# A change to a kernel

A Trainium2 kernel in raw Bass. Each change is traced through the code before it is run; then its result is given, and at the end why.

## The inputs

From the reference program:

~~~python
D_MODEL = 1024
BATCH = 1
SEQ = 256
DEPTH = 1
HEAD_DIM = 128
DSA_HEADS = 4
MOBA_HEADS = 4
IDX_HEADS = 8
IDX_DIM = 64
DSA_TOPK_MAX = 256
MOBA_BLOCK = 256
MOBA_TOPK = 3
D_FF = -(-8 * D_MODEL // 768) * 256
ROPE_THETA = 10000.0
EPS = 1e-6
NEG = -1e30
DSA_Q_BLOCK = 128
MOBA_Q_BLOCK = 32
DSA_W = DSA_HEADS * HEAD_DIM
MOBA_W = MOBA_HEADS * HEAD_DIM
IN_SIZES = (DSA_W, DSA_W, DSA_W, IDX_HEADS * IDX_DIM, IDX_DIM, IDX_HEADS,
            MOBA_W, MOBA_W, MOBA_W, D_MODEL, D_MODEL)
IN_W = sum(IN_SIZES)
N_MOD = 6
DEPTH_2 = 2
N_A_LAYERS = DEPTH_2 // 2
N_B_LAYERS = DEPTH_2 - N_A_LAYERS
D_FF_2 = 2816
CONV_WIDTH = 3
N_HEADS = 16
HEAD_DIM_2 = D_MODEL // N_HEADS
N_KV_GROUPS = 4
HEADS_PER_GROUP = N_HEADS // N_KV_GROUPS
CMP_BLOCK = 32
CMP_STRIDE = 16
CMP_HIDDEN = 4 * HEAD_DIM_2
SEL_BLOCK = 64
N_SELECT = 16
WINDOW = 512
N_BRANCH = 3
N_KV_SLOTS = 6
QUERY_CHUNK = 32
FORCE_SCORE = 1e9
MASK_SCORE = -1e30
_drawn_inputs = setup_inputs
def setup_inputs(seed=0):
    out = dict(first_inputs(seed))
    for name, value in second_inputs(seed + 1).items():
        if name != "x":
            out[name + "_2"] = value
    return out
def setup_inputs(seed=0):
    import zlib
    import numpy as np
    out = dict(_drawn_inputs(seed))
    spreads = {}
    factors = {'g_mix_norm': 3.996,
     'g_ffn_norm': 2.802,
     'g_q_dsa': 8.0,
     'g_k_dsa': 8.0,
     'g_q_moba': 8.0,
     'g_k_moba': 8.0,
     'ffn_norm_2': 4.331,
     'kv_norm_2': 8.0,
     'cmp_pos_2': 3.219,
     'cmp_b1_2': 61.434,
     'k_norm_2': 8.0,
     'q_norm_2': 8.0}
    for name, (base, spread) in spreads.items():
        noise = np.random.default_rng([zlib.crc32(name.encode()), seed]).standard_normal(out[name].shape)
        drawn = base * np.exp(spread * noise) if base else spread * noise
        out[name] = __import__('jax').numpy.asarray(drawn.astype(out[name].dtype))
    for name, factor in factors.items():
        out[name] = (out[name] * factor).astype(out[name].dtype)
    return out
~~~

## The kernel

This version passes the check below. Parts that the changes do not touch are left out, as marked.

~~~python
from contextlib import ExitStack
import numpy as np
import concourse.bass as bass
from concourse import mybir
ALU = mybir.AluOpType
ACT = mybir.ActivationFunctionType
F32 = mybir.dt.float32
F32R = mybir.dt.float32r
BF16 = mybir.dt.bfloat16
AX = mybir.AxisListType
P = 128
T = 256
TT = T // P
D = 1024
KT = D // P
FF = 2816
GC = 256
NJ = FF // GC
UNIT = 2048
RING = 3
EARLY = 6
EARLY_MODS = (2, 0, 3)
HD = 128
NH = 4
IH, ID = 8, 64
TOPK = 64
NQ, DH, NG = 16, 64, 4
CB, CS = 32, 16
NC = (T - CB) // CS + 1
EPS = 1e-6
NEG = -1e30
TAKEN = -3e38
HI_SCALE = (IH ** -0.5) * (ID ** -0.5)
C_ID, C_SEL, C_COSH, C_SINH = 0, 128, 256, 512
C_COSI, C_SINI, C_MASK, C_CM, C_CV, C_END = 768, 896, 1024, 1280, 1312, 1344
def constant_table():
    t = np.zeros((P, C_END), np.float32)
    t[:, C_ID:C_ID + P] = np.eye(P, dtype=np.float32)
    t[0:P:32, C_SEL:C_SEL + P] = 1.0
    for dim, at_cos, at_sin in ((HD, C_COSH, C_SINH), (ID, C_COSI, C_SINI)):
        inv = np.float32(10000.0) ** (-np.arange(0, dim, 2, dtype=np.float32) / np.float32(dim))
        ang = np.arange(T, dtype=np.float32)[:, None] * inv[None, :].astype(np.float32)
        cos, sin = np.cos(ang).astype(np.float32), np.sin(ang).astype(np.float32)
        for tt in range(TT):
            rows = slice(tt * P, (tt + 1) * P)
            t[:, at_cos + tt * dim:at_cos + (tt + 1) * dim] = np.concatenate([cos[rows], cos[rows]], 1)
            t[:, at_sin + tt * dim:at_sin + (tt + 1) * dim] = np.concatenate([-sin[rows], sin[rows]], 1)
    q, k = np.arange(P)[:, None], np.arange(P)[None, :]
    t[:, C_MASK + P:C_MASK + 2 * P] = np.where(k <= q, 0.0, NEG)
    end = np.arange(NC) * CS + CB - 1
    for tt in range(TT):
        ok = end[None, :] <= (np.arange(P) + tt * P)[:, None]
        t[:, C_CM + tt * 16:C_CM + tt * 16 + NC] = np.where(ok, 0.0, -NEG)
        t[:, C_CV + tt * 16:C_CV + tt * 16 + NC] = ok
    return t
NSA_STEPS = [(g, qt) for g in range(NG) for qt in range(TT)]
def nsa_units(step):
    return [(br, kt) for br in range(2) for kt in range(NSA_STEPS[step][1] + 1)]
def make_plan():
    plan, units = [], []
    def add(kind, **a):
        item = dict(a, kind=kind)
        plan.append(item)
        return item
    def lin(stage, chunk, parts, before_evac=()):
        for part in range(parts):
            add("lin", stage=stage, chunk=chunk, part=part, parts=parts, unit=len(units))
            units.append((stage, chunk, part))
        plan.extend(before_evac)
        add("evac", stage=stage, chunk=chunk)
    def tgroup(stage, n, **a):
        return [dict(a, kind="tp", stage=stage, g=g) for g in range(n)]
    def ffn(f, stage, norm, then=None, begun=False):
        body = add("ffn", f=f, stage=stage, norm=norm, unit=len(units) - (2 if begun else 0), begun=begun)
        for j in range(NJ + 1):
            if j < NJ and not (begun and j == 0):
                units.extend([(stage, j, 0), (stage, j, 1)])
            if j > 0:
                units.append((stage + "_d", j - 1, 0))
        for q in range(4):
            if q == 3 and then:
                plan.extend(tgroup("norm", 2, norm=then))
            add("dn", of=body, q=q)
    def norm_rest(n):
        plan.extend(tgroup("norm", 4, norm=n)[2:])
        add("square")
    def begin_glu(stage, norm):
        u = len(units)
        units.extend([(stage, 0, 0), (stage, 0, 1)])
        add("gu", unit=u, sub=0)
        norm_rest(norm)
        add("gu", unit=u, sub=1)
    def lin_out(stage, then, inside=()):
        part(stage, 0, 0, 2, inside=inside)
        part(stage, 0, 1, 2)
        plan.extend(evac(stage, 0))
        add("lin", stage=stage, chunk=1, part=0, parts=2, unit=len(units))
        units.append((stage, 1, 0))
        by_token_tile(stage, 1, 1, 2, between=tgroup("norm", 2, norm=then))
    def nsa_attention():
        pairs, unit = 2 * len(NSA_STEPS), 0
        add("nsa")
        add("nq", pair=0)
        add("nmax", pair=0)
        for i in range(pairs + 4):
            if i < pairs:
                add("nexp", pair=i)
            if 1 <= i <= pairs:
                add("nscale", pair=i - 1)
            if i + 1 < pairs:
                add("nq", pair=i + 1)
                add("nmax", pair=i + 1)
            if 1 <= i < 3:
                add("cs2", tt=i - 1)
                plan.append(dict(kind="tp", stage="pc", g=0, c=i - 1, tt=i - 1))
            if i < 2:
                add("cs", tt=i)
            if i % 2 == 0 and 2 <= i <= pairs:
                step = i // 2 - 1
                for br, kt in nsa_units(step):
                    plan.append(dict(kind="tp", stage="pn", g=0, c=unit, step=step, br=br, kt=kt, last=(br, kt) == nsa_units(step)[-1]))
                    unit += 1
            if i % 2 and 3 <= i <= pairs + 1:
                add("nv", step=(i - 3) // 2)
            if i % 2 == 0 and 4 <= i <= pairs + 2:
                add("nout", step=(i - 4) // 2)
    def norm(n, plain):
        if plain:
            plan.extend(tgroup("norm", 4, norm=n))
            add("square")
        else:
            add("square")
            add("scale_x", norm=n)
            plan.extend(tgroup("normf", 4, norm=n))
    def attention(items):
        steps = []
        for i in range(len(items) + 2):
            s = []
            if i < len(items):
                s += [dict(items[i], kind="qk"), dict(items[i], kind="sm")]
            if 1 <= i <= len(items):
                s.append(dict(items[i - 1], kind="tp", stage="p", g=0))
            if i >= 2:
                s.append(dict(items[i - 2], kind="pv"))
            steps.append(s)
        return steps
    def by_token_tile(stage, chunk, number, parts, between=(), behind=(), last=False):
        u = len(units)
        units.append((stage, chunk, number))
        for tt in range(TT):
            add("lin", stage=stage, chunk=chunk, part=number, parts=parts, unit=u, sub=tt, subs=TT, by_tt=True)
            add("evac", stage=stage, chunk=chunk, tt=tt)
            if tt == 0:
                plan.extend(between)
        plan.extend(behind)
        if not last:
            add("then split", unit=u)
    def part(stage, chunk, number, parts, after=(), inside=()):
        subs = len(inside) if inside else 1
        for q in range(subs):
            add("lin", stage=stage, chunk=chunk, part=number, parts=parts, unit=len(units), sub=q, subs=subs)
            if inside:
                plan.extend(inside[q])
        units.append((stage, chunk, number))
        for a in after:
            plan.extend(a)
        add("then split", unit=len(units) - 1)
    def evac(stage, chunk=0):
        return [dict(kind="evac", stage=stage, chunk=chunk)]
    def mod(m, half):
        return [dict(kind="mod", m=m, half=half)]
    def mod_load(m):
        return mod(m, 0) + mod(m, 1)
    def mod_row(m, half):
        return [dict(kind="tp", stage="mrow", g=m, c=half)]
    def mod_rows(m):
        return mod_row(m, 0) + mod_row(m, 1)
    def mod_sum(m):
        return [dict(kind="tp", stage="mod", g=m)]
    def topk(tt, piece):
        return [dict(kind="topk", tt=tt, piece=piece)]
    def spread(steps, parts):
        n = 4 * parts
        quarters = [sum(steps[k * len(steps) // n:(k + 1) * len(steps) // n], []) for k in range(n)]
        return [quarters[4 * p_:4 * p_ + 4] for p_ in range(parts)]
    index = [[dict(kind="ix", tt=tt, pair=pr)] for tt in range(TT) for pr in range(4)]
    add("init")
    add("square")
    plan.extend(mod_load(2) + mod_load(0) + mod_rows(2) + mod_sum(2))
    add("scale_x", norm=0)
    plan.extend(mod_rows(0) + mod_sum(0))
    add("mod_a", norm=0, half=0)
    plan.extend(tgroup("normf", 4, norm=0)[:2])
    add("then split", unit=-RING)
    plan.extend(mod_load(3) + mod_load(1))
    add("lin", stage="qi", chunk=0, part=0, parts=2, unit=0, sub=0, subs=1)
    units.append(("qi", 0, 0))
    plan.extend(mod_rows(3) + mod_sum(3) + mod_rows(1) + mod_sum(1))
    add("mod_a", norm=0, half=1)
    plan.extend(tgroup("normf", 4, norm=0)[2:])
    add("then split", unit=3 - RING)
    part("qi", 0, 1, 2, [evac("qi"), mod(4, 0)])
    part("ki", 0, 0, 1, [mod_row(4, 0), evac("ki"), mod(4, 1)])
    part("qb", 0, 0, 2, [mod_row(4, 1), tgroup("ki", 1), mod(5, 0)])
    part("qb", 0, 1, 2, [mod_sum(4), tgroup("qi", 2), mod_row(5, 0), evac("qb"), mod(5, 1)])
    part("kb", 0, 0, 2, [mod_row(5, 1), mod(6, 0)])
    part("kb", 0, 1, 2, [mod_sum(5), tgroup("qb", 2), mod_row(6, 0), evac("kb"), mod(6, 1)], [index[0], [], index[1], index[2]])
    part("vb", 0, 0, 2, [mod_row(6, 1)], [index[3], [], index[4], index[5]])
    part("vb", 0, 1, 2, [mod_sum(6), tgroup("kb", 2), evac("vb")], [index[6], [], index[7], []])
    steps = attention([dict(b="moba", h=h, tt=tt) for h in range(NH) for tt in range(TT)])
    inside = spread(steps, 4)
    part("ga", 0, 0, 2, [topk(0, 0)], inside[0])
    part("ga", 0, 1, 2, [evac("ga"), topk(0, 1)], inside[1])
    part("ga", 1, 0, 2, [topk(0, 2)], inside[2])
    part("ga", 1, 1, 2, [evac("ga", 1), topk(0, 3), mod(7, 0)], inside[3])
    part("qa", 0, 0, 2, [mod_row(7, 0), mod(7, 1), topk(1, 0)])
    part("qa", 0, 1, 2, [mod_row(7, 1), evac("qa"), mod(8, 0)])
    part("ka", 0, 0, 2, [mod_sum(7), mod_row(8, 0), mod(8, 1), topk(1, 1)])
    part("ka", 0, 1, 2, [tgroup("qa", 2), mod_row(8, 1), evac("ka"), mod(9, 0)])
    part("va", 0, 0, 2, [mod_sum(8), mod_row(9, 0), mod(9, 1), topk(1, 2)])
    part("va", 0, 1, 2, [tgroup("ka", 2), mod_row(9, 1), evac("va"), topk(1, 3)])
    steps = attention([dict(b="dsa", h=h, tt=tt) for h in range(NH) for tt in range(TT)])
    inside = spread(steps, 3)
    part("gb", 0, 0, 2, [], inside[0])
    part("gb", 0, 1, 2, [evac("gb")], inside[1])
    part("gb", 1, 0, 2, [tgroup("o", 4)[:2]], inside[2])
    part("gb", 1, 1, 2, [evac("gb", 1), tgroup("o", 4)[2:]])
    add("sigmoid")
    part("bb", 0, 0, 1, [mod(10, 0)])
    part("ba", 0, 0, 1, [evac("bb", 0), mod_row(10, 0), mod(10, 1)])
    part("bb", 1, 0, 1, [mod_sum(9), mod_row(10, 1), evac("ba", 0), evac("bb", 1), tgroup("merged", 4)[:2]])
    add("mod_a", norm=1, half=0)
    by_token_tile("ba", 1, 0, 1, behind=mod(11, 0))
    part("out1", 0, 0, 2, [mod_row(11, 0), mod(11, 1)], [tgroup("merged", 4)[2:], mod_sum(10)])
    part("out1", 0, 1, 2, [mod_row(11, 1), evac("out1", 0)])
    part("out1", 1, 0, 2)
    by_token_tile("out1", 1, 1, 2, last=True)
    add("square")
    plan.extend(mod_sum(11))
    add("scale_x", norm=1)
    plan.extend(tgroup("normf", 4, norm=1)[:2])
    add("gu", unit=len(units), sub=0)
    plan.extend(tgroup("normf", 4, norm=1)[2:])
    add("gu", unit=len(units), sub=1)
    add("then split", unit=len(units) - 1)
    units.extend([("f0", 0, 0), ("f0", 0, 1)])
    ffn(0, "f0", 1, then=2, begun=True)
    begin_glu("f1", 2)
    ffn(1, "f1", 2, then=3, begun=True)
    begin_glu("cv", 3)
    for j in range(4):
        add("glu", j=j, unit=len(units) - (0 if j else 2))
        if j:
            units.extend([("cv", j, 0), ("cv", j, 1)])
    conv = [[dict(kind="conv", g=g)] for g in range(4)]
    part("cb", 0, 0, 2, [conv[0]])
    part("cb", 0, 1, 2, [evac("cb", 0), conv[1]])
    part("cb", 1, 0, 2, [conv[2]])
    plan.extend(tgroup("cb", 4)[:2] + conv[3])
    by_token_tile("cb", 1, 1, 2)
    lin_out("co", 4, [tgroup("cb", 4)[2:], []])
    begin_glu("f2", 4)
    ffn(2, "f2", 4, then=5, begun=True)
    part("kv", 0, 0, 2, inside=[tgroup("norm", 4, norm=5)[2:] + [dict(kind="square")], []])
    part("kv", 0, 1, 2)
    plan.extend(evac("kv", 0))
    part("kv", 1, 0, 2)
    part("kv", 1, 1, 2, [[dict(kind="tp", stage="kvt", g=g, c=0) for g in range(4)], evac("kv", 1), [dict(kind="xp", s=0)]])
    part("kv", 2, 0, 2, [[dict(kind="xp", s=1)]])
    part("kv", 2, 1, 2, [[dict(kind="tp", stage="kvt", g=g, c=1) for g in range(2)], evac("kv", 2)])
    part("cm", 0, 0, 2, [tgroup("norm", 4, norm=6)[:2]])
    part("cm", 0, 1, 2, [tgroup("norm", 4, norm=6)[2:], [dict(kind="square")], evac("cm", 0)])
    part("cm", 1, 0, 2, [[dict(kind="tp", stage="kvt", g=g, c=2) for g in range(2)],
                         [dict(kind="tp", stage="hc", g=0, c=0), dict(kind="cmp", s=0)]])
    part("cm", 1, 1, 2, [evac("cm", 1)])
    add("gu", unit=len(units), sub=0)
    plan.extend([dict(kind="tp", stage="kc", g=0), dict(kind="tp", stage="hc", g=0, c=1)])
    add("gu", unit=len(units), sub=1)
    units.extend([("f3", 0, 0), ("f3", 0, 1)])
    add("cmp", s=1)
    ffn(3, "f3", 6, then=7, begun=True)
    part("qg", 0, 0, 2, inside=[tgroup("norm", 4, norm=7)[2:] + [dict(kind="square")], []])
    part("qg", 0, 1, 2, [evac("qg", 0)])
    lin("gn", 0, 1)
    lin("qg", 1, 2, before_evac=tgroup("qn", 2, c=0))
    plan.extend(tgroup("qn", 2, c=1))
    nsa_attention()
    lin_out("wo", 8)
    begin_glu("f4", 8)
    ffn(4, "f4", 8, begun=True)
    full, s = [], 0
    def split(upto):
        nonlocal s
        while s <= upto and s < len(units):
            full.append(dict(kind="split", unit=s))
            s += 1
    for item in plan:
        if item["kind"] == "then split":
            split(item["unit"] + RING)
            continue
        full.append(item)
        if item["kind"] == "lin" and "sub" not in item:
            split(item["unit"] + RING)
        if item["kind"] == "glu":
            split(item["unit"] + 1 + RING)
        if item["kind"] == "ffn":
            n = 3 * NJ
            item["have"] = s
            s = min(item["unit"] + n + RING, len(units))
    count = {}
    def number(key, n=1):
        count[key] = count.get(key, 0) + n
        return count[key] - n
    raw, issue = {}, []
    unit_raw, pair_after, pi_of = {}, {}, {}
    def transfer(*entry):
        r = number("early") if entry[0] == "mod" and entry[1] in EARLY_MODS else EARLY + number("ring")
        raw[r] = entry
        issue.append(r)
        return r
    last_p = None
    for item in full:
        k = item["kind"]
        item["n"] = number("kind " + k)
        if k == "split":
            unit_raw[item["unit"]] = transfer("unit", item["unit"])
        if k == "mod":
            item["raw"] = transfer("mod", item["m"], item["half"])
        if k == "lin" and item["part"] == 0 and item.get("sub", 0) == 0:
            if (item["stage"], item["chunk"]) in (("qg", 0), ("wo", 0)) and count["pi"] % 2:
                number("pi")
            pi_of[item["stage"], item["chunk"]] = item["pi"] = number("pi")
            item["pair_before"] = count.get(f"pair{item['pi'] % 2}", 0)
        elif k in ("lin", "evac"):
            item["pi"] = pi_of[item["stage"], item["chunk"]]
        if k == "lin" and item.get("by_tt") and item["sub"] == 0:
            item["half"] = number("half")
        if k == "evac":
            st = item["stage"]
            if item.get("tt") == 0:
                item["half"] = count["half"] - 1
            if st not in ("out1", "co", "wo") and item.get("tt") != 0:
                pair_after[item["pi"]] = number(f"pair{item['pi'] % 2}") + 1
            if st in ("qi", "qb", "kb", "qa", "ka"):
                item["rope"] = number("rope")
            if st in ("qb", "kb", "qa", "ka", "qg") or (st == "kv" and item["chunk"]):
                item["nq"] = number("nq")
        if k == "cmp" and item["s"] == 0:
            item["nq"] = number("nq")
        if k == "tp":
            item["tg"] = number("tg")
            if item["stage"] == "mrow":
                item["of"] = number("mrow") // 2
            if item["stage"] in PAIRED:
                item["hl"] = number("hl")
            if item["stage"] != "p" and last_p is not None and item["tg"] - last_p[0] <= 2:
                item["outputs"] = last_p[1] + 1
            if item["stage"] == "p":
                last_p = item["tg"], count.get("it tp", 0)
        if k == "ffn":
            item["tg"], item["hl"], item["gi"] = number("tg", NJ), number("hl", NJ), number("gi", NJ)
            for u in range(item["have"], min(item["unit"] + 3 * NJ + RING, len(units))):
                unit_raw[u] = transfer("unit", u)
        if k == "glu":
            item["tg"], item["gi"] = number("tg"), number("gi")
        if k in ("gu", "ffn", "glu", "nsa"):
            item["pairs_before"] = [count.get(f"pair{q}", 0) for q in range(2)]
        if k in ("qk", "sm", "pv") or (k == "tp" and item["stage"] == "p"):
            item["it"] = number("it " + k)
    find, made = {}, {}
    for item in full:
        k, st = item["kind"], item.get("stage")
        if k == "tp" and st == "mrow":
            find["of", item["g"]] = item["of"]
        if k == "tp" and st == "mod":
            find["sum of", find["of", item["g"]]] = item["tg"]
        if k == "tp":
            key = item["it"] if st == "p" else (item["c"], item["g"]) if "c" in item else item["g"]
            find["tg", st, key] = item["tg"]
            if st == "pn" and item["last"]:
                find["tg", "step", item["step"]] = item["tg"]
            if st in ("norm", "normf", "o", "merged", "cb"):
                made = dict(made, **{str(2 * item["g"] + q): item["tg"] for q in range(2)})
        if k == "lin":
            find["pi", st, item["chunk"]] = item["pi"]
            find["unit", st, item["chunk"]] = item["unit"]
        if k == "glu":
            find["glu tg"] = item["tg"]
        if k == "mod":
            find["raw", item["m"], item["half"]] = item["raw"]
        if k in ("lin", "gu", "ffn", "glu"):
            item["need"] = made
    freed = {r: ("raw_done", e[1] + 1) if e[0] == "unit" else ("t_done", find["tg", "mrow", (e[2], e[1])] + 1) for r, e in raw.items()}
    return full, units, raw, issue, unit_raw, find, pair_after, freed
def turn(r):
    return (r - EARLY) // RING + 1
PAIRED = ("norm", "normf", "o", "merged")
def two_block_program(nc, A, out):
    plan, units, raws, issue, unit_raw, find, pair_after, freed = make_plan()
    def rows(w):
        return w.rearrange("(k p) n -> p k n", p=P)
    w_mod, w_in = rows(A["w_mod"][0]), rows(A["w_in"][0])
    gate_up = [rows(A["w_gate_up"][0])] + [rows(A["ffn_w_gate_up_2"][l, i]) for l in range(2) for i in range(2)]
    down = [rows(A["w_down"][0])] + [rows(A["ffn_w_down_2"][l, i]) for l in range(2) for i in range(2)]
    in_at = dict(qa=0, ka=512, va=1024, qi=1536, ki=2048, qb=2120, kb=2632, vb=3144, ga=3656, gb=4680)
    plain = dict(ba=A["w_br_dsa"][0], bb=A["w_br_moba"][0], out1=A["w_out"][0], co=A["conv_w_out_2"][0],
                 kv=A["kv_w_2"], wo=A["nsa_w_o_2"][0])
    def unit_source(u):
        stage, c, part = units[u]
        ks = slice(4 * part, 4 * part + 4)
        if stage in in_at:
            if stage == "ki":
                return w_in[:, :, in_at["ki"]:in_at["ki"] + ID + IH], KT * (ID + IH)
            at = in_at[stage] + 512 * c
            return w_in[:, ks, at:at + 512], UNIT
        if stage in plain:
            return rows(plain[stage])[:, ks, 512 * c:512 * c + 512], UNIT
        if stage == "cb":
            return rows(A["conv_w_in_2"][0])[:, ks, 512 * c:512 * c + 512], UNIT
        if stage == "cv":
            v = rows(A["conv_w_in_2"][0])[:, ks, D:3 * D].rearrange("p k (s n) -> p k s n", s=2)
            return v[:, :, :, GC * c:GC * c + GC], UNIT
        if stage == "qg":
            return rows(A["nsa_w_qg_2"][0])[:, ks, 512 * c:512 * c + 512], UNIT
        if stage == "gn":
            return rows(A["nsa_w_qg_2"][0])[:, :, D:D + 48], KT * 48
        if stage == "cm":
            return rows(A["cmp_w1_2"][c])[:, 8 * part:8 * part + 8, :], UNIT
        f = int(stage[1])
# ... lines 430 to 432 left out
    with ExitStack() as ctx:
        def sb(name, shape, dt=F32):
            return ctx.enter_context(nc.sbuf_tensor(name, [P, *shape], dt))
        sems = {}
        def sem(name):
            if name not in sems:
                sems[name] = ctx.enter_context(nc.semaphore(name))
            return sems[name]
# ... lines 441 to 477 left out
        def carve(*shape):
            n = int(np.prod(shape))
            v = arena[:, used[0]:used[0] + n]
            used[0] += n
            assert used[0] <= arena_size, (used[0], arena_size)
            if len(shape) == 1:
                return v
            names = "abcd"[:len(shape)]
            return v.rearrange(f"p ({' '.join(names)}) -> p {' '.join(names)}",
                               **{k: s for k, s in zip(names[1:], shape[1:])})
# ... lines 488 to 559 left out
        bank = [ctx.enter_context(nc.psum_tensor(f"bank{b}", [P, 512], F32)) for b in range(8)]
        def mask_of(item):
            if item["b"] == "dsa":
                return mask_d[:, item["tt"], 0:P * (item["tt"] + 1)]
            return const[:, C_MASK + P * (1 - item["tt"]):C_MASK + 2 * P]
        def wait_group(eng, tg):
            eng.wait_ge(sem(f"t_free{tg % 2}"), tg // 2 + 1)
        def wait_bank(eng, tg):
            if tg >= 2:
                eng.wait_ge(sem(f"t_free{tg % 2}"), tg // 2)
        def wait_pair(eng, pi):
            eng.wait_ge(sem(f"pair_free{pi % 2}"), pair_after[pi])
        def wait_product(eng, stage, chunk):
            eng.wait_ge(sem("unit_used"), find["unit", stage, chunk] + 1)
# ... lines 574 to 576 left out
        def unit_view(ring, u, shape):
            v = ring[:, u % RING, 0:int(np.prod(shape))]
            names = "abc"[:len(shape)]
            return v.rearrange(f"p ({' '.join(names)}) -> p {' '.join(names)}",
                               **{k: s for k, s in zip(names[1:], shape[1:])})
        def unit_size(u):
            return unit_source(u)[1]
        class Tick:
            def __init__(self, eng, name):
                self.eng, self.sem, self.count = eng, sem(name), 0
            def __call__(self, ins):
                ins.then_inc(self.sem, 1)
                self.count += 1
                return self.count
            def wait(self, n=None):
                self.eng.wait_ge(self.sem, self.count if n is None else n)
            def step(self, ins):
                self(ins)
                self.wait()
        def ffn_loop():
            return 3, 3
        block = ctx.enter_context(nc.Block())
        @block.sync
        def _(sp):
            def fill(slot, words, src):
                v, full = raw[:, slot, 0:words], sem(f"raw_full{slot}")
                if len(src.shape) == 3:
                    sp.dma_start(v.rearrange("p (k n) -> p k n", k=src.shape[1]), src).then_inc(full, 32)
                    return
                v = v.rearrange("p (k s n) -> p k s n", k=src.shape[1], s=2)
                for half_ in range(2):
                    sp.dma_start(v[:, :, half_, :], src[:, :, half_, :]).then_inc(full, 16)
# ... lines 609 to 618 left out
            while at < len(issue):
# ... lines 620 to 642 left out
                if r >= RING + EARLY:
                    name, value = freed[r - RING]
                    sp.wait_ge(sem(name), value)
                if raws[r][0] == "mod":
                    _, m, hf_ = raws[r]
                    src, words = w_mod[:, 4 * hf_:4 * hf_ + 4, 512 * m:512 * m + 512], UNIT
# ... lines 649 to 658 left out
            def inverse_root(dst, src, width, scale, done):
                tick.step(pool.tensor_scalar(src, src, 1.0 / width, EPS, ALU.mult, ALU.add))
                n = dst.free_size() if callable(dst.free_size) else dst.free_size
                hv = half[0:dst.shape[0], 0:n]
                if len(dst.shape) == 3:
                    hv = hv.rearrange("p (a b) -> p a b", a=dst.shape[1])
                ins = pool.tensor_tensor(dst, src, hv, ALU.pow)
                if scale != 1.0:
                    tick.step(ins)
                    ins = pool.tensor_scalar(dst, dst, scale, None, ALU.mult)
                ins.then_inc(sem(done), 1)
# ... lines 670 to 702 left out
        def _(act):
# ... lines 704 to 714 left out
            def split(u, r, gate):
                act.wait_ge(sem(f"raw_full{r % RING}"), 32 * turn(r))
                if gate is not None:
                    act.wait_ge(sem("unit_used"), gate)
                words = unit_size(u)
                act.activation(w_hi[:, u % RING, 0:words], raw[:, r % RING, 0:words], ACT.Copy)\
                   .then_inc(sem("hi_ready"), 1)
            for item in plan:
# ... lines 723 to 821 left out
                if k == "evac":
# ... lines 823 to 825 left out
                    if st == "cb" and item.get("tt") == 0:
                        act.wait_ge(sem("half_done"), item["half"] + 1)
                    elif st not in ("ba", "bb", "out1", "co", "wo"):
                        wait_product(act, st, c)
                    if st in ("qi", "qb", "kb", "qa", "ka"):
# ... lines 831 to 842 left out
                    elif st in ("va", "vb"):
# ... lines 844 to 847 left out
                        ins.then_inc(free, 1)
                    elif st in ("ga", "gb"):
                        for tt in range(TT):
                            ins = act.activation(sig[:, tt, 0 if st == "ga" else 1, 512 * c:512 * c + 512], b[tt][:, :], ACT.Copy)
# ... lines 852 to 904 left out
                if k == "sigmoid":
                    act.wait_ge(sem("o_ready"), 2 * NH * TT)
                    act.dma_start(b_row[0:1, :], A["b_mod"][0:1, 5 * D:6 * D]).then_inc(sem("b_row_full"), 16)
                    for c_ in range(2):
                        wait_pair(act, find["pi", "gb", c_])
                    for tt in range(TT):
                        for a in range(2):
# ... lines 912 to 956 left out
                        def next_split(q):
                            u = item["unit"] + (2 + 3 * (jb - 1) if jb else 0) + q + RING
                            if u >= len(units) or u < item["have"]:
                                return
                            split_at(u)
                        def split_at(u):
                            act.wait_ge(sem(f"raw_full{unit_raw[u] % RING}"), 32 * turn(unit_raw[u]) + two(32))
                            act.wait_ge(sem("unit_used"), u - RING + 1 + two(3))
                            act.activation(w_hi[:, u % RING, :], raw[:, unit_raw[u] % RING, :], ACT.Copy)\
                               .then_inc(sem("hi_ready"), 1)
# ... lines 967 to 992 left out
        def _(dve):
            tick = Tick(dve, "dve_tick")
            updates, after_norm, after_update = [0], [], []
            def lo_split(u, r, two=lambda a: 0):
                dve.wait_ge(sem("hi_ready"), u + 1 + two(3))
                words = unit_size(u)
                dve.tensor_tensor(w_lo[:, u % RING, 0:words], raw[:, r % RING, 0:words],
                                  w_hi[:, u % RING, 0:words].bitcast(F32), ALU.subtract).then_inc(sem("raw_done"), 1)
            def rope(dst, src, cos, sin, heads, w, done=None):
                n = heads * w
                s3 = src.rearrange("p (h w) -> p h w", h=heads)
                a3 = rope_a[:, 0:n].rearrange("p (h w) -> p h w", h=heads)
                b3 = rope_b[:, 0:n].rearrange("p (h w) -> p h w", h=heads)
                def over(t):
                    return t.unsqueeze(1).to_broadcast([P, heads, t.shape[-1]])
                tick(dve.tensor_tensor(a3, s3, over(cos), ALU.mult))
                tick(dve.tensor_tensor(b3[:, :, 0:w // 2], s3[:, :, w // 2:w], over(sin[:, 0:w // 2]), ALU.mult))
                tick.step(dve.tensor_tensor(b3[:, :, w // 2:w], s3[:, :, 0:w // 2], over(sin[:, w // 2:w]), ALU.mult))
                ins = dve.tensor_tensor(dst, rope_a[:, 0:n], rope_b[:, 0:n], ALU.add)
                tick.step(ins) if done is None else ins.then_inc(sem(done), 1)
# ... lines 1013 to 1027 left out
            def wait_rows(item, st, c):
                if item.get("tt") == 0:
                    dve.wait_ge(sem("half_done"), item["half"] + 1)
                else:
                    wait_product(dve, st, c)
            for item in plan:
# ... lines 1034 to 1044 left out
                if k == "mod_a":
                    n = item["norm"]
                    for g in range(6 * n, 6 * n + 4):
                        if n or g % 2 == item["half"]:
                            wait_group(dve, find["tg", "mod", g])
                    c = slice(0, 8) if n else slice(4 * item["half"], 4 * item["half"] + 4)
                    dve.scalar_tensor_tensor(mod_s[:, n, c], modc[:, n, 8:16][:, c], 1.0, cols1[:, 8 * n:8 * n + 8][:, c],
# ... lines 1052 to 1057 left out
                if k == "tp":
# ... lines 1059 to 1061 left out
                    if st == "mrow" and item["c"]:
# ... lines 1063 to 1065 left out
                        dve.tensor_tensor(a, b[:, :], a, ALU.add).then_inc(free, 1)
                    if st == "mod":
                        dve.wait_ge(sem("t_done"), tg + 1)
                        which = g // 2
# ... lines 1070 to 1122 left out
                if k == "evac":
                    st, c, pi = item["stage"], item["chunk"], item["pi"]
                    b = [bank[2 * (pi % 2) + tt] for tt in range(TT)]
                    free = sem(f"pair_free{pi % 2}")
                    if st in ("ba", "bb"):
                        dve.wait_ge(sem("sig_ready"), 1)
                        if st == "ba":
                            wait_pair(dve, find["pi", "bb", c])
                        for tt in range(TT) if "tt" not in item else [item["tt"]]:
                            wait_rows(item, st, c)
# ... lines 1133 to 1366 left out
                        def next_lo(q):
                            u = item["unit"] + (2 + 3 * (jb - 1) if jb else 0) + q + RING
                            if u >= len(units) or u < item["have"]:
                                return
                            lo_split(u, unit_raw[u], two)
# ... lines 1372 to 1407 left out
        def _(pe):
            def free_pairs(item, pairs=(0, 1)):
                for q in pairs:
                    if item["pairs_before"][q]:
                        pe.wait_ge(sem(f"pair_free{q}"), item["pairs_before"][q])
            def three(dst, hi, lo, whi, wlo, start, stop):
                pe.matmul(dst, hi, whi, start=start, stop=False)
                pe.matmul(dst, hi, wlo, start=False, stop=False)
                return pe.matmul(dst, lo, whi, start=False, stop=stop)
            def glu_unit(u, half_, need=None, two=lambda a: 0, kks=range(4)):
                pe.wait_ge(sem("raw_done"), u + 1 + two(3))
                for kk in kks:
                    kt = 4 * half_ + kk
                    if need is not None and kt % 2 == 0:
                        wait_group(pe, need[str(kt)])
                    wv = [r_[:, u % RING, 512 * kk:512 * kk + 512] for r_ in (w_hi, w_lo)]
                    for tt in range(TT):
                        ins = three(bank[tt][:, :], h_hi[:, kt, tt * P:(tt + 1) * P], h_lo[:, kt, tt * P:(tt + 1) * P],
                                    wv[0], wv[1], kt == 0, kt == KT - 1)
                return ins
            def down_product(u, fb, kk, nb, tt, start, stop):
                at = D * kk + 512 * nb
                return three(bank[2 + 2 * tt + nb][:, :], f_hi[:, fb, kk, tt * P:(tt + 1) * P], f_lo[:, fb, kk, tt * P:(tt + 1) * P],
                             w_hi[:, u % RING, at:at + 512], w_lo[:, u % RING, at:at + 512], start, stop)
            def glu_transposes(tg, gi, two=lambda a: 0, one=0):
                if tg >= 2:
                    pe.wait_ge(sem(f"t_free{tg % 2}"), tg // 2 + one)
                for tt in range(TT):
                    pe.wait_ge(sem("act_ready"), 2 * gi + tt + 1 + two(2))
                    for kk in range(2):
                        ins = pe.transpose(bank[6 + tg % 2][:, kk * T + tt * P:kk * T + (tt + 1) * P],
                                           glu_a[:, tt, kk * P:(kk + 1) * P], ident)
                ins.then_inc(sem("t_done"), 1)
            for item in plan:
# ... lines 1442 to 1449 left out
                if k == "lin":
# ... lines 1451 to 1470 left out
                    n = {"ki": 72, "gn": 48}.get(st, 512)
                    k0 = {"ba": 4, "bb": 0}.get(st, 4 * part)
                    kts = range(KT) if n < 512 else range(k0, k0 + 4)
                    single = st in ("ki", "gn", "ba", "bb")
                    for q, kt in enumerate(kts):
                        if "by_tt" not in item and q * subs // len(kts) != sub:
# ... lines 1477 to 1491 left out
                if k == "tp":
# ... lines 1493 to 1497 left out
                    if st == "mrow":
# ... lines 1499 to 1506 left out
                        for kk in range(4):
                            ins = pe.matmul(b[32 * kk:32 * kk + 32, :], c_act[:, 4 * hh + kk, :], wv[:, kk, :], start=True, stop=True)
                    elif st == "mod":
                        wait_group(pe, find["tg", "mrow", (1, g)])
                        a = acc[:, find["of", g] % 2, :]
# ... lines 1512 to 1744 left out
_INS = ["x", "c", "w_mod", "b_mod", "g_mix_norm", "g_ffn_norm", "w_in", "g_q_dsa", "g_k_dsa", "g_q_moba", "g_k_moba",
# ... lines 1746 to 1748 left out
def kernel(**inputs):
# ... lines 1750 to 1755 left out
    for name in _INS:
        a = _np.ascontiguousarray(inputs[name])
        arrays[f"in_{name}_dram"] = a
        args[name] = nc.dram_tensor(f"in_{name}_dram", a.shape, _mybir.dt.from_np(a.dtype), kind="ExternalInput").ap()
    arrays["const_dram"] = constant_table()
    args["const"] = nc.dram_tensor("const_dram", (P, C_END), F32, kind="ExternalInput").ap()
    out = nc.dram_tensor("out_0_dram", (T, D), F32, kind="ExternalOutput").ap()
# ... lines 1763 to 1766 left out
~~~

## The check

Each version is built for the chip and then run in the instruction-level simulator with its race detector on. The run must end, and the outputs must be finite and agree with the reference within bounds. A version can fail by a data race, a semaphore race, a deadlock, NaN or inf, wrong values, a read of memory that it has not written, or a refusal by the build. The simulator fills memory that was never written with NaN and refuses most reads of bytes that still belong to an earlier tile. The race detector takes semaphore waits and drains, with what follows from them, as order. Queue order serves between TensorE's matmuls and transposes, except in the row-tile case below; on another engine it does not order a compute instruction's write after an earlier compute instruction's read, whatever the distance. It also counts as data races, when nothing orders them, two engines on one PSUM bank and 32-partition quadrant, reads included; two matmuls from different row tiles of one tiling mode into one bank and quadrant; and two Pool instructions in which different Q7 cores both read or both write the same 16 partitions, the cores being counted from each operand's start partition. A wait on an engine's compute instruction covers its earlier compute instructions. Most reads of SBUF or PSUM bytes last written under another tensor's name are refused, padding included.

## Change 1, to the kernel above

~~~diff
--- before.py
+++ after.py
@@ -220,13 +220,13 @@
     part("va", 0, 0, 2, [mod_sum(8), mod_row(9, 0), mod(9, 1), topk(1, 2)])
     part("va", 0, 1, 2, [tgroup("ka", 2), mod_row(9, 1), evac("va"), topk(1, 3)])
     steps = attention([dict(b="dsa", h=h, tt=tt) for h in range(NH) for tt in range(TT)])
-    inside = spread(steps, 3)
+    inside = spread(steps, 4)
     part("gb", 0, 0, 2, [], inside[0])
     part("gb", 0, 1, 2, [evac("gb")], inside[1])
     part("gb", 1, 0, 2, [tgroup("o", 4)[:2]], inside[2])
-    part("gb", 1, 1, 2, [evac("gb", 1), tgroup("o", 4)[2:]])
+    part("gb", 1, 1, 2, [evac("gb", 1)], inside[3])
     add("sigmoid")
-    part("bb", 0, 0, 1, [mod(10, 0)])
+    part("bb", 0, 0, 1, [tgroup("o", 4)[2:], mod(10, 0)])
     part("ba", 0, 0, 1, [evac("bb", 0), mod_row(10, 0), mod(10, 1)])
     part("bb", 1, 0, 1, [mod_sum(9), mod_row(10, 1), evac("ba", 0), evac("bb", 1), tgroup("merged", 4)[:2]])
     add("mod_a", norm=1, half=0)
~~~

### Trace

1. The hunks, in order.
 - `inside = spread(steps, 4)` cuts the dsa attention steps into 16 slices instead of 12.
 - `part("gb", 1, 1, ...)` gains `inside[3]` and loses `tgroup("o", 4)[2:]`. It now has 4 subs instead of 1.
 - `part("bb", 0, 0, ...)` gains `tgroup("o", 4)[2:]` ahead of `mod(10, 0)`.
 - `tgroup("o", 4)[:2]` stays behind `part("gb", 1, 0, ...)`.
 - Touched are the order of qk/sm/tp/pv on all engines, the `tg` numbers (banks 6 and 7), `o_ready` and `t_free0/1`.

2. Slices. `attention` on 8 items gives 10 steps. Step i holds qk and sm of item i, the p transpose of item i-1, and pv of item i-2. With `n = 16` the bounds `k * 10 // 16` for k = 0..16 are 0, 0, 1, 1, 2, 3, 3, 4, 5, 5, 6, 6, 7, 8, 8, 9, 10.
 - `inside[0]` holds steps 0-1.
 - `inside[1]` holds steps 2-4.
 - `inside[2]` holds steps 5-6.
 - `inside[3]` holds steps 7-9.
 No step is lost or repeated. Before the change, `n = 12` put all 10 steps into `inside[0..2]`.

3. State behind `gb(1, 0)`. The last attention step run is step 6: qk and sm of item 6, the p transpose of item 5, pv of item 4. The pv of items 5, 6 and 7 come in steps 7, 8 and 9, inside `gb(1, 1)`, hence after the two "o" transposes in the plan.

4. Does group "o" g = 0, 1 need dsa outputs as data? `k0 = {"ba": 4, "bb": 0}` gives the moba product `bb` kt 0..3 and the dsa product `ba` kt 4..7, and `made` maps group g to kt 2g and 2g+1. So g = 0, 1 hold moba heads, whose 8 items finished in the `ga` parts. As data, these two groups may come early. The operands raise no fault.

5. Does the moved second half arrive in time? `bb(0, 0)` uses kt 0..3 only, made by g = 0, 1. `ba(0, 0)` uses kt 4..7 and follows `o[2:]`, so its `need` carries those groups. All pv items precede `o[2:]`. That move closes.

6. Bank ordering around the early "o" groups. Planning has a rule for a transpose that follows a p transpose:
 `if item["stage"] != "p" and last_p is not None and item["tg"] - last_p[0] <= 2: item["outputs"] = last_p[1] + 1`.
 `last_p` is set by `last_p = item["tg"], count.get("it tp", 0)`, read before the item's own `number("it tp")`, so it is that item's `it`. The moba phase used it = 0..7, so dsa item 5 has it = 13. With x the tg of that p transpose, "o" g = 0 gets tg x+1 and g = 1 gets x+2. Both are within 2, so both get `outputs = 14`.

7. What does 14 count? ScalarE waits `sem("o_ready"), 2 * NH * TT`, which is 16 and the number of attention items, so `o_ready` goes up once per finished item. `outputs` = 14 then asks that item it = 13, dsa item 5, be finished. That needs its pv, and `pv` is a TensorE product. The wait using `outputs` sits in the left-out lines of the tp branches; the engine that writes the transpose bank is TensorE, so the natural place is ahead of the transpose there.

8. Follow it on TensorE's stream: step 6 ..., "o" g = 0 with a wait for 14 outputs, then `gb(1, 1)` with step 7 and pv of item 5. At the wait only items up to dsa item 4 (it = 12) have had their pv, so the count can reach 13. The increment to 14 depends on a product behind the wait in the same instruction stream. The Trainium skill's overview gives each engine its own instruction stream and program counter, so nothing passes that wait.

9. Did the earlier version ever meet this? It placed all pv before any non-p transpose: the moba parts insert only `topk`, `evac` and `mod` loads between slices, and their first `mod_row` follows `inside[3]`. The old `o[:2]` followed step 9, with it = 15 and outputs = 16, all issued. The new order is the first to put a non-p transpose between a p transpose and its pv.

10. Remaining places. `evac("gb", 1)` still follows the last sub. `sigmoid` waits for 16 outputs and now follows step 9. Neither adds a fault; neither is reached if step 8 holds.

11. Weighing. The slices and data needs close. The `outputs` value of 14 ahead of pv item 13 blocks on every schedule. If the unseen lines did not wait on it, a bank race would be the alternative, but the plan computes the field for just this wait. The forecast is a hang, with TensorE stopped at the first early "o" transpose.

Verdict before the run: it deadlocks (chance of passing: 6 in 100).

### Result

The version deadlocked.

~~~text
DeadlockException: Deadlock detected!
simulate(): machine quiescent with 18 timeline(s) still parked — deadlock:
  core 0 I-1297: parked on SemWait { wait: SyncWait { sync_type: semaphore, id: 112, ant_name: Some("t_done"), wait_mode: sem_ge_imm, wait_value: Some(59), wait_reg: None }, receive_overhead_ns: 8 }
  core 0 I-141: parked on SemWait { wait: SyncWait { sync_type: semaphore, id: 111, ant_name: Some("raw_done"), wait_mode: sem_ge_imm, wait_value: Some(25), wait_reg: None }, receive_overhead_ns: 0 }
  core 0 I-3024: parked on SemWait { wait: SyncWait { sync_type: semaphore, id: 133, ant_name: Some("hi_t"), wait_mode: sem_ge_imm, wait_value: Some(5), wait_reg: None }, receive_overhead_ns: 7 }
  core 0 I-5554: parked on SemWait { wait: SyncWait { sync_type: semaphore, id: 145, ant_name: Some("o_ready"), wait_mode: sem_ge_imm, wait_value: Some(14), wait_reg: None }, receive_overhead_ns: 12 }
  core 0 I-937: parked on SemWait { wait: SyncWait { sync_type: semaphore, id: 116, ant_name: Some("ss_ready"), wait_mode: sem_ge_imm, wait_value: Some(2), wait_reg: None }, receive_overhead_ns: 35 }
[cut]
~~~

## Trying a fix

Steps 6 to 8 found this fault: I-5554 is parked on `o_ready` at 14, the `outputs` value of the early "o" groups. The message is cut. A repair can put `tgroup("o", 4)[:2]` behind `inside[3]`, which holds the remaining pv items, yet ahead of `bb(0, 0)`.

~~~diff
--- before.py
+++ after.py
@@ -224,6 +224,6 @@
     part("gb", 0, 0, 2, [], inside[0])
     part("gb", 0, 1, 2, [evac("gb")], inside[1])
-    part("gb", 1, 0, 2, [tgroup("o", 4)[:2]], inside[2])
-    part("gb", 1, 1, 2, [evac("gb", 1)], inside[3])
+    part("gb", 1, 0, 2, [], inside[2])
+    part("gb", 1, 1, 2, [evac("gb", 1), tgroup("o", 4)[:2]], inside[3])
     add("sigmoid")
     part("bb", 0, 0, 1, [tgroup("o", 4)[2:], mod(10, 0)])
~~~

After step 9 every pv is issued, so `outputs` = 16 can be met. The transposes keep their passing order, and `bb(0, 0)` still finds kt 0 to 3 made. The attention stays in four slices and `o[2:]` stays behind `bb(0, 0)`. The remaining risk is in left-out lines: `o[2:]` now follows `sigmoid`, and a buffer shared between them could race. That seems less likely than a pass. Chance of passing: 83 in 100.

The patched version passed the check.

The pass confirms that the deadlock is gone with all ten attention steps planned ahead of the "o" groups; the patched version was not run on a chip. The patch cures the fault and keeps four slices and the late `o[2:]`. It gives up placing `o[:2]` ahead of `gb(1, 1)`. Directly behind `add("sigmoid")` is another place, untested. The buffer race feared in the forecast was a guess at left-out lines, and none was reported.

## Why change 1 failed

A transpose other than a p transpose, planned at most two tg behind a p transpose, asks for that item's output, by `item["tg"] - last_p[0] <= 2`. The item's `pv` must therefore precede the transpose on TensorE. Before the change, `spread(steps, 3)` finished all ten steps ahead of the first "o" group.

A chip would hang too (not run): the Trainium skill's page on debugging hangs names unsatisfiable semaphore waits as a cause.

The trace in hindsight. The forecast was right. Steps 6 to 8 decided it.

Step 9 is loosely false in "all pv before any non-p transpose": `tgroup("qa", 2)` and `mod_row(7, 0)` precede every dsa `pv`. What holds is its last sentence, that no such transpose came between a p transpose and its own `pv`.

Step 7 inferred what `o_ready` counts from the 16 in the sigmoid wait, and placed the wait on TensorE by guess, the line being left out. The result settles that the wait exists and its value. The unmet `t_done` >= 59 bears out the engine: "o" g = 0 has tg 58 by a count through the plan, so its transpose had not completed.

To carry over. When attention steps are redistributed over parts, check each transpose group inserted between slices: if the plan makes it wait for the output of the latest p transpose, that item's `pv` must already stand earlier in the plan.
